# A change to a kernel

A Trainium2 kernel in raw Bass. Each change is traced through the code before it is run; then its result is given, and at the end why.

## The inputs

From the reference program:

~~~python
D_MODEL = 1024
BATCH = 1
SEQ = 512
DEPTH = 1
GRID_W = 64
CTX_LEN = 256
N_MIXERS = 4
EPS = 1e-6
N_MOD = 6
FNET_GROUPS = 4
FNET_GROUP_DIM = D_MODEL // FNET_GROUPS
NA_HEADS = 16
NA_HEAD_DIM = D_MODEL // NA_HEADS
NA_WIN_ROWS = 8
NA_WIN_COLS = 16
SG_CHUNK = 128
SG_GROUPS = 4
SG_DIM = D_MODEL
SG_GROUP_DIM = SG_DIM // SG_GROUPS
ATT_HEADS = 16
ATT_KV_HEADS = 4
ATT_GROUP = ATT_HEADS // ATT_KV_HEADS
ATT_HEAD_DIM = D_MODEL // ATT_HEADS
ATT_Q_BLOCK = 128
ROPE_THETA = 10000.0
FFN_DIM = 2816
FFN_CONV = 3
MIX_WIDTH = D_MODEL
RWKV_WIDTH = MIX_WIDTH // 2
POOL_WIDTH = MIX_WIDTH - RWKV_WIDTH
HEAD_SIZE = 64
N_HEADS = RWKV_WIDTH // HEAD_SIZE
D_DECAY_LORA = max(32, int(round(1.8 * RWKV_WIDTH ** 0.5 / 32)) * 32)
D_AAA_LORA = max(32, int(round(1.8 * RWKV_WIDTH ** 0.5 / 32)) * 32)
D_GATE_LORA = max(32, int(round(0.6 * RWKV_WIDTH ** 0.8 / 32)) * 32)
POOL_WINDOWS = (2, 4, 8, 16)
N_POOL_GROUPS = len(POOL_WINDOWS)
RWKV_COLS = sum(SPLIT_SIZES[:6])
def setup_inputs(seed=0):
    out = dict(first_inputs(seed))
    for name, value in second_inputs(seed + 1).items():
        if name != "x":
            out[name + "_2"] = value
    return out
def setup_inputs(seed=0):
    import zlib
    import numpy as np
    out = dict(_drawn_inputs(seed))
    spreads = {}
    factors = {'b_mod': 4.217,
     'g_norm_mix': 8.0,
     'g_norm_ffn': 7.515,
     'b_ffn_conv': 38.191,
     'w_lora_up_2': 7.835,
     'a0_2': 4.908,
     'ln_b_2': 8.0,
     'k_k_2': 3.08}
    for name, (base, spread) in spreads.items():
        noise = np.random.default_rng([zlib.crc32(name.encode()), seed]).standard_normal(out[name].shape)
        drawn = base * np.exp(spread * noise) if base else spread * noise
        out[name] = jnp.asarray(drawn.astype(out[name].dtype))
    for name, factor in factors.items():
        out[name] = (out[name] * factor).astype(out[name].dtype)
    return out
~~~

## The kernel

This version passes the check below. Parts that the changes do not touch are left out, as marked.

~~~python
from contextlib import ExitStack
import numpy as np
import concourse.bass as bass
from concourse import mybir
P = 128
T = 512
D = 1024
KT = D // P
F = 2816
FT = F // P
TT_ = T // P
FG = 256
NCOS = T // 2 + 2
NSIN = T // 2
NF = NCOS + NSIN
RW = 512
HS = 64
PAIRS = RW // P
CH = 64
NCH = T // CH
NCP = NCH // 2
EPS = 1e-6
GN_EPS = 64e-5
L2_EPS = 1e-12
KAPPA = float(np.exp(-0.5))
WINDOWS = (2, 4, 8, 16)
PADW = 16
LEVELS = (1, 2, 4, 8, 16, 32)
IN_STARTS_RW = [1536, 1600] + [s + P * p for p in range(PAIRS) for s in (512, 0, 1024)]
IN_STARTS = IN_STARTS_RW + [1696 + P * g for g in range(len(WINDOWS))]
U_DFT = 0
U_FNET = 1
# ... lines 33 to 36 left out
U_IN = U_DN1 + FT
U_OUT = U_IN + len(IN_STARTS)
U_UP2 = U_OUT + KT
U_DN2 = U_UP2 + 2 * FT
NU = U_DN2 + FT
RING = 4
AHEAD = 3
VEC = {}
NVEC = 0
# ... lines 46 to 51 left out
NCONST = 3 * P + len(WINDOWS) * PADW
NMASK = 4 * P + len(LEVELS) * P + P
INVERT = range(2, len(LEVELS) + 1)
LAST = len(LEVELS)
def fnet_bank(m):
    return 6 if m == 0 else (m - 1) % 4
class Buffers:
    def __init__(self, bank, MB, MK, planes, TT, T, U, X, AA, BT, KT, VT, MT, GH, S, RP, y, ysq, OV, sd):
        self.bank, self.MB, self.MK, self.planes, self.TT, self.T = bank, MB, MK, planes, TT, T
        self.U, self.X, self.AA, self.BT, self.KT, self.VT = U, X, AA, BT, KT, VT
        self.MT, self.GH, self.S, self.RP, self.y, self.ysq, self.OV, self.sd = MT, GH, S, RP, y, ysq, OV, sd
def _per_level(inner, outer):
    return [x.format(n=n) for n in INVERT for x in inner + (outer if n < LAST else [])]
PE_STEPS = (["tA", "tB", "tK", "tV"] + [f"L{i}" for i in range(NCP)] + [f"K{i}" for i in range(NCP)] + ["t1a", "t1b"]
            + _per_level(["U{n}a", "U{n}b", "D{n}a", "D{n}b"], ["t{n}a", "t{n}b"])
            + ["AV", "GHa", "GHb", "RP", "OV", "MTa", "MTb", "Na", "Nb"] + [f"S{c}" for c in range(1, NCH - 1)]
            + ["Y", "mean", "var"])
VE_STEPS = (["tB"] + [f"L{i}" for i in range(NCP)] + [f"K{i}" for i in range(NCP)] + ["D1a", "D1b", "t1b"]
            + _per_level(["D{n}a", "D{n}b"], ["t{n}b"])
            + ["GHb", "RP", "MTa", "MTb", "Na", "Nb"] + [f"S{c}" for c in range(1, NCH - 1)]
            + ["Y", "yc", "yn", "out"])
AC_STEPS = (["planes", "tA", "tK", "tV", "t1a"] + _per_level(["U{n}a", "U{n}b"], ["t{n}a"])
            + ["AV", "GHa", "OV", "sq", "sd", "affine"])
PO_STEPS = ["zero"] + [f"X{n}" for n in INVERT]
def at(steps, pair, name):
    return pair // 2 * len(steps) + steps.index(name) + 1
def in_turns(pair_program):
    for first in range(0, PAIRS, 2):
        for _ in zip(pair_program(first), pair_program(first + 1)):
            pass
def build(nc, a_vec, a_const, a_mask, a_x, a_xt, a_cs, a_wmod, a_w, a_lora, a_pool, out):
    f32, f32r = mybir.dt.float32, mybir.dt.float32r
    ACT = mybir.ActivationFunctionType
    ALU = mybir.AluOpType
    MUL, ADD, SUB, MAX = ALU.mult, ALU.add, ALU.subtract, ALU.max
    with ExitStack() as ctx:
        lo_edge = (nc.sbuf_base + 63) // 64 * 64
        place = [lo_edge]
        def reserve(n_floats):
            o = place[0]
            place[0] += (4 * n_floats + 31) // 32 * 32
            return o
        def view(name, shape, offset, dt=f32):
            return nc.alloc_sbuf_tensor_at(name, shape, dt, offset=offset)
        def fresh(name, shape, dt=f32):
            return view(name, shape, reserve(int(np.prod(shape[1:]))), dt)
        raw = fresh("raw", [P, RING, D])
        o_whi, o_wlo = reserve(RING * D), reserve(RING * D)
        w_hi = view("w_hi", [P, RING, D], o_whi, f32r)
        w_lo = view("w_lo", [P, RING, D], o_wlo, f32r)
        xT = fresh("xT", [P, KT, T])
        o_act = reserve(2 * KT * T)
        act_hi = view("act_hi", [P, KT, T], o_act, f32r)
        act_lo = view("act_lo", [P, KT, T], o_act + 4 * KT * T, f32r)
        o_hid = reserve(2 * FT * T)
# ... lines 107 to 123 left out
        def v(name, i=0, n=1):
            return vec[:, VEC[name] + i:VEC[name] + i + n]
        def mod(which, m):
            return mods[:, which * KT + m:which * KT + m + 1]
# ... lines 128 to 145 left out
        o_tb = o_misc + 4 * 4 * T
        def tiles(name, first, n=1):
            return view(name, [P, n, T], o_hid + 4 * T * first)
        rA, rR, rB, rK = (tiles(n, 4 * i, 4) for i, n in enumerate(("rA", "rR", "rB", "rK")))
        rV, rBonus, rG = tiles("rV", 16, 4), tiles("rBonus", 20, 4), tiles("rG", 24, 4)
        pooled = tiles("pooled", 28, 4)
# ... lines 152 to 157 left out
        w_pool = view("w_pool", [P, len(WINDOWS), P], o_tb + 4 * T)
        pool_a = view("pool_a", [P, PADW + T], o_misc)
        pool_b = view("pool_b", [P, PADW + T], o_hid + 4 * T * 42)
        pool_c = view("pool_c", [P, PADW + T], o_hid + 4 * T * 32)
        pchunk = fresh("pchunk", [P, PAIRS, NCH])
        assert place[0] <= nc.sbuf_usable_end, (place[0], nc.sbuf_usable_end)
        act_out = view("act_out", [P, KT, T], o_act)
        def half_set(n, **places):
            def w(name, shape):
                return view(f"{name}{n}", shape, places[name])
            return Buffers(
                MB=w("MB", [P, NCP, 4, P]), MK=w("MK", [P, NCP, 4, P]), planes=w("planes", [P, NCP, 4, P]), TT=w("TT", [P, NCP, 2, P]),
                T=w("T", [P, NCP, 2, P]), U=w("U", [P, NCP, 2, P]), X=w("X", [P, NCP, 2, P]), AA=w("AA", [P, NCP, 2, P]),
                BT=w("BT", [P, T]), KT=w("KT", [P, T]), VT=w("VT", [P, T]),
                MT=view(f"MT{n}", [P, NCH, P], places["planes"]), GH=view(f"GH{n}", [P, 2, 2 * NCP, HS], places["planes"] + 8 * T),
                S=view(f"S{n}", [P, NCH, P], places["U"]), RP=view(f"RP{n}", [P, T], places["X"]),
                y=view(f"y{n}", [P, T], places["T"]), ysq=view(f"ysq{n}", [P, T], places["T"] + 4 * T),
                OV=view(f"OV{n}", [P, T], places["AA"]), sd=view(f"sd{n}", [P, T], places["AA"] + 4 * T), bank=4 * n)
        t4 = 4 * T
        sets = [half_set(0, MB=o_act, MK=o_act + 4 * t4, planes=o_act + 8 * t4, TT=o_hid + 32 * t4, T=o_hid + 34 * t4, U=o_hid + 36 * t4,
                         X=o_hid + 38 * t4, AA=o_hid + 40 * t4, BT=o_act + 12 * t4, KT=o_act + 13 * t4, VT=o_act + 14 * t4),
                half_set(1, MB=o_whi, MK=o_whi + 4 * t4, planes=o_wlo, TT=o_wlo + 4 * t4, T=o_wlo + 6 * t4, U=o_hid + 42 * t4,
                         X=o_misc, AA=o_misc + 2 * t4, BT=o_misc + 4 * t4, KT=o_act + 15 * t4, VT=o_rstd)]
        mask4 = sumsq
        mask_lv = view("mask_lv", [P, len(LEVELS) + 1, P], o_acc)
        mask_bd = mask_lv[:, len(LEVELS), :]
        ps = ctx.enter_context(nc.psum_tensor("ps", [P, 8, T], f32))
        sems = {}
        def sem(name):
            if name not in sems:
                sems[name] = ctx.enter_context(nc.semaphore(name))
            return sems[name]
        raw_full = [sem(f"raw_full{i}") for i in range(RING)]
        wm_full = [sem(f"wm_full{i}") for i in range(3)]
        hi_done, lo_done = sem("hi_done"), sem("lo_done")
        unit_used = sem("unit_used")
        for n in ("loaded_vec", "loaded_const", "loaded_cs", "loaded_xt", "loaded_lora", "loaded_masks"):
            sem(n)
        tensor_step, vector_step, scalar_step, pool_step = ([sem(f"{e}_step{i}") for i in range(2)] for e in ("tensor", "vector", "scalar", "pool"))
        v_chain, a_chain = sem("v_chain"), sem("a_chain")
        block = ctx.enter_context(nc.Block())
        def step_waits(eng, p):
            def on(sems_, steps):
                return lambda name: eng.wait_ge(sems_[p % 2], at(steps, p, name))
            return on(tensor_step, PE_STEPS), on(vector_step, VE_STEPS), on(scalar_step, AC_STEPS), on(pool_step, PO_STEPS)
        def ffn_sems(s):
            return {n: sem(f"f{s}_{n}") for n in ("gate_read", "act_in", "silu", "val_read", "hid", "hid_hi", "hid_lo", "c1", "c2",
                                                  "down_tile", "x_new", "nx_hi", "nx_sq", "nx_lo", "nx_sum", "stat", "sd", "rstd")}
        @block.sync
        def _(sp):
# ... lines 208 to 211 left out
            sp.dma_start(const[:, :], a_const).then_inc(sem("loaded_const"), 16)
            def load_unit(u, slot, turn):
                sp.dma_start(raw[:, slot, :], a_w[u]).then_inc(raw_full[slot], 16)
            def load_wm(i):
                if i >= 3:
                    sp.wait_ge(sem("wm_used"), i - 2)
                sp.dma_start(wm_ring[:, i % 3, :], a_wmod[i]).then_inc(wm_full[i % 3], 16)
            u = 0
            for i in range(6 * KT):
# ... lines 221 to 223 left out
                if i in (10, 16, 17, 18) or (i > 19 and i % 3 == 0):
                    if u >= RING:
                        sp.wait_ge(lo_done, u - RING + 1)
                    load_unit(u, u % RING, 0)
                    u += 1
            def load_through(first, last):
                n = first
                while n % RING and n < last:
                    sp.wait_ge(lo_done, n - RING + 1)
                    load_unit(n, n % RING, 0)
                    n += 1
                turns = (last - n) // RING
                if turns > 1:
                    with sp.Fori(0, turns) as i:
                        for j in range(RING):
                            sp.wait_ge(lo_done, i * RING + (n + j - RING + 1))
                            sp.dma_start(raw[:, j, :], a_w[bass.ds(i * RING + (n + j), 1)].rearrange("a p n -> p (a n)")).then_inc(raw_full[j], 16)
                    n += turns * RING
                while n < last:
                    sp.wait_ge(lo_done, n - RING + 1)
                    load_unit(n, n % RING, 0)
                    n += 1
# ... lines 246 to 248 left out
            sp.dma_start(g_lora[:, :], a_lora[:, 2, :]).then_inc(sem("loaded_lora"), 16)
            sp.dma_start(w_pool[:, :, :], a_pool).then_inc(sem("loaded_lora"), 16)
            load_through(U_UP0 + 8, U_OUT + 2)
            sp.wait_ge(sem("za_read"), PAIRS)
            sp.wait_ge(sem("in_read"), len(IN_STARTS))
            sp.dma_start(mask4[:, :], a_mask[:, 0:4 * P]).then_inc(sem("loaded_masks"), 16)
            sp.dma_start(mask_lv[:, :, :], a_mask[:, 4 * P:].rearrange("p (l t) -> p l t", t=P)).then_inc(sem("loaded_masks"), 16)
# ... lines 256 to 261 left out
        def _(pool):
            def low(u, slot):
                pool.wait_ge(hi_done, u + 1)
                nc.gpsimd.tensor_tensor(w_lo[:, slot, :], raw[:, slot, :], w_hi[:, slot, :].bitcast(f32), SUB).then_inc(lo_done, 1)
            def low_through(first, last):
                assert first % RING == 0
                with pool.Fori(0, (last - first) // RING) as i:
                    for j in range(RING):
                        low(i * RING + (first + j), j)
                for u in range(first + (last - first) // RING * RING, last):
                    low(u, u % RING)
            low_through(0, U_OUT)
            u_next = U_OUT
            n_step = [0, 0]
            def pair(p):
                pe_did, ve_did, ac_did, _ = step_waits(pool, p)
                b = sets[p % 2]
                def did(name, ins):
                    n_step[p % 2] += 1
                    assert at(PO_STEPS, p, name) == n_step[p % 2]
                    ins.then_inc(pool_step[p % 2], 1)
                if p >= 2:
                    pool.wait_ge(vector_step[p % 2], at(VE_STEPS, p - 2, "out"))
                else:
                    pool.wait_ge(sem("in_done"), 1)
                for h in range(2):
                    other = slice((1 - h) * HS, (2 - h) * HS)
                    for k in (0, 2):
                        ins = nc.gpsimd.memset(b.planes[other, :, k + h, :], 0.0)
                        if (h, k) != (1, 2):
                            n_chain[0] += 1
                            ins.then_inc(sem("pool_chain"), 1)
                            pool.wait_ge(sem("pool_chain"), n_chain[0])
                did("zero", ins)
                yield
                for n in INVERT:
                    if n == 2:
                        ve_did(f"L{NCP - 1}")
                    else:
                        pe_did(f"U{n - 1}b")
                    for c in range(NCP):
                        ins = nc.gpsimd.tensor_tensor(b.X[:, c, :, :], b.MB[:, c, 0:2, :], mask_lv[:, n - 1:n, :].to_broadcast([P, 2, P]), MUL)
                        if c < NCP - 1:
                            n_chain[0] += 1
                            ins.then_inc(sem("pool_chain"), 1)
                    did(f"X{n}", ins)
                    yield
            n_chain = [0]
            pool.wait_ge(sem("loaded_masks"), 32)
            in_turns(pair)
            while u_next % RING:
                low(u_next, u_next % RING)
                u_next += 1
            low_through(u_next, NU)
        @block.scalar
        def _(act):
            def after(s, n):
                act.wait_ge(s, n)
            def high(u, slot, turn, first=False):
                act.wait_ge(raw_full[slot], 16 * (turn + 1))
                if not first:
                    act.wait_ge(unit_used, u - RING + 1)
                nc.scalar.activation(w_hi[:, slot, :], raw[:, slot, :], ACT.Copy).then_inc(hi_done, 1)
            def high_n(u):
                if u < NU:
                    high(u, u % RING, u // RING, u < RING)
            n_chain = [0]
            def chain(ins):
                n_chain[0] += 1
                ins.then_inc(a_chain, 1)
                act.wait_ge(a_chain, n_chain[0])
            after(sem("loaded_vec"), 16)
            nc.scalar.activation(c_silu, v("c", 0, KT), ACT.Silu).then_inc(sem("c_silu"), 1)
            for t in range(TT_):
                after(sem(f"loaded_x{t}"), 16)
                chain(nc.scalar.activation(junk[:, :], x_tok[:, t, :], ACT.Square, accum_out=x_ss[:, t:t + 1]))
            nc.scalar.activation(x_ss, x_ss, ACT.Sqrt, bias=v("eps"), scale=1.0 / D).then_inc(sem("x_sd"), 1)
            after(sem("loaded_cs"), 16)
            nc.scalar.activation(cs_hi, cs_raw[:, :, :].rearrange("p a b -> p (a b)"), ACT.Copy).then_inc(sem("cs_hi"), 1)
            after(sem("x_rstd"), 1)
            for t in range(TT_):
                nc.scalar.activation(xn_hi[:, t * D:(t + 1) * D], x_tok[:, t, :], ACT.Copy, scale=x_ss[:, t:t + 1]).then_inc(sem("xn_hi"), 1)
            after(sem("cs_lo"), 1)
            for m in range(KT):
                b = 2 * (m % 3)
                after(sem("seq_mm"), m + 1)
                nc.scalar.activation(y_raw[:, m, 0:NCOS], ps[:, b, 0:NCOS], ACT.Copy).then_inc(sem("y_raw"), 1)
                nc.scalar.activation(y_raw[:, m, NCOS:NF], ps[:, b + 1, 0:NSIN], ACT.Copy).then_inc(sem("y_raw"), 1)
            for u in range(AHEAD):
                high_n(u)
            after(sem("dc"), 1)
            nc.scalar.activation(y_hi.rearrange("p (m f) -> p m f", f=NF)[:, :, 0], y_dc, ACT.Copy).then_inc(sem("dc_hi"), 1)
            for m in range(KT):
                nc.scalar.activation(y_hi[:, m * NF + 1:(m + 1) * NF], y_raw[:, m, 1:NF], ACT.Copy, scale=gain[:, m:m + 1]).then_inc(sem("y_hi"), 1)
            high_n(AHEAD)
            for t in range(KT):
                after(sem("chan_mm"), t + 1)
                nc.scalar.activation(q_buf[:, t % 2, :], ps[:, 2 * (t % 3) + 1, 0:NSIN], ACT.Copy).then_inc(sem("q_new"), 1)
                after(sem("f_new"), t + 1)
                nc.scalar.activation(act_hi[:, t, :], f_buf[:, t % 2, :], ACT.Copy).then_inc(sem("f_hi"), 1)
            def squares(s_new, s_sq, m, dst, ready=None):
                after(s_new, m + 1)
                if ready is not None:
                    after(*ready)
                nc.scalar.activation(dst, xT[:, m, :], ACT.Square).then_inc(s_sq, 1)
# ... lines 367 to 369 left out
            def root(s_stat, s_sd):
                after(s_stat, 1)
                nc.scalar.activation(rstd[:, :], ps[:, 6, :], ACT.Sqrt, bias=v("eps"), scale=1.0 / D).then_inc(s_sd, 1)
            root(sem("x0_stat"), sem("x0_sd"))
            for m in range(KT):
                after(sem("t_new"), m + 1)
                if m >= 2:
                    after(sem("a_lo"), m - 1)
                nc.scalar.activation(a_buf[:, m % 2, :], t_buf[:, m % 2, :], ACT.Identity, bias=mod(SH2, m), scale=gain2[:, m:m + 1]).then_inc(sem("a_new"), 1)
                after(sem("a_new"), m + 1)
                nc.scalar.activation(act_hi[:, m, :], a_buf[:, m % 2, :], ACT.Copy).then_inc(sem("a_hi"), 1)
            def ffn(stage, u_up, u_dn):
                s = ffn_sems(stage)
                def up_pair(i, first):
                    for q in range(2):
                        j = 2 * i + q
                        for h in range(2):
                            off = u_up + 2 * q + h + AHEAD
                            high(4 * i + off, off % RING, i + off // RING)
                        if stage == 0:
                            act.wait_ge(unit_used, u_up + 2 * j + 1)
                            if not first:
                                act.wait_ge(s["hid_lo"], j - 1)
                            nc.scalar.activation(g_buf[:, q, :], ps[:, 2 * q, :], ACT.Identity, bias=b_conv(j), scale=tap(1, j)).then_inc(s["c1"], 1)
                        act.wait_ge(s["act_in"], j + 1)
                        nc.scalar.activation(g_buf[:, q, :], g_buf[:, q, :], ACT.Silu).then_inc(s["silu"], 1)
                        act.wait_ge(s["hid"], j + 1)
                        nc.scalar.activation(hid_hi[:, bass.ds(j * T, T)], g_buf[:, q, :], ACT.Copy).then_inc(s["hid_hi"], 1)
                up_pair(0, True)
                with act.Fori(1, FT // 2) as i:
                    up_pair(i, False)
                for kt in range(FT):
                    high_n(u_dn + kt + AHEAD)
            def b_conv(j):
                return vec[:, bass.ds(VEC["b_conv"] + j, 1)]
            def tap(k, j):
                return vec[:, bass.ds(VEC["conv"] + k * FT + j, 1)]
            def next_input(s, m, g):
                after(s["x_new"], m + 1)
                nc.scalar.activation(act_hi[:, m, :], xT[:, m, :], ACT.Copy, scale=v(g, m)).then_inc(s["nx_hi"], 1)
                nc.scalar.activation(sumsq[:, :] if m == 0 else sq_buf[:, m, :], xT[:, m, :], ACT.Square).then_inc(s["nx_sq"], 1)
            after(sem("wm_used"), 6 * KT)
# ... lines 412 to 414 left out
            for m in range(KT):
                after(s0["x_new"], m + 1)
                nc.scalar.activation(act_hi[:, m, :], xT[:, m, :], ACT.Copy, scale=g_both[:, m:m + 1]).then_inc(s0["nx_hi"], 1)
                nc.scalar.activation(sumsq[:, :] if m == 0 else sq_buf[:, m, :], xT[:, m, :], ACT.Square).then_inc(s0["nx_sq"], 1)
                nc.scalar.activation(sq_mid[:, m, :], xT[:, m, :], ACT.Square, scale=v("g_mid", m)).then_inc(s0["nx_sq"], 1)
            after(s0["stat"], 1)
            nc.scalar.activation(sumsq[:, :], ps[:, 6, :], ACT.Sqrt, bias=v("eps"), scale=1.0 / D).then_inc(s0["sd"], 1)
            after(sem("mid_ms"), 1)
            nc.scalar.activation(rstd[:, :], rstd[:, :], ACT.Sqrt).then_inc(sem("mid_sd"), 1)
# ... lines 424 to 428 left out
            for i in range(len(IN_STARTS)):
# ... lines 430 to 437 left out
                if 2 <= i < 2 + 3 * PAIRS and (i - 2) % 3 == 2:
# ... lines 439 to 444 left out
                    after(sem("in_read"), 3 + 3 * p)
                    nc.scalar.activation(sq[:, 0, :], pk[:, 0, :], ACT.Square, scale=v("k_k", p)).then_inc(sem("sq_ready"), 1)
                    after(sem("ss_mm"), p + 1)
                    nc.scalar.activation(nr[:, 0, :], ps[:, 6, :], ACT.Sqrt).then_inc(sem("nr_ready"), 1)
                    after(sem("cs_ready"), p + 1)
                    chain(nc.scalar.activation(iv[:, 0, :], cs[:, 0, :], ACT.Exp, scale=KAPPA))
                    chain(nc.scalar.activation(sg[:, 0, :], sg[:, 0, :], ACT.Exp, scale=-KAPPA))
                    nc.scalar.activation(cs[:, 0, :], cs[:, 0, :], ACT.Exp, scale=-KAPPA).then_inc(sem("exps"), 1)
                    after(sem("g_mm"), p + 1)
                    nc.scalar.activation(rG[:, p, :], ps[:, 7, :], ACT.Copy).then_inc(sem("g_read"), 1)
            n_step = [0, 0]
            def pair(p):
                pe_did, ve_did, ac_did, po_did = step_waits(act, p)
                b = sets[p % 2]
                def did(name, ins):
                    n_step[p % 2] += 1
                    assert at(AC_STEPS, p, name) == n_step[p % 2], name
                    ins.then_inc(scalar_step[p % 2], 1)
                def copy(name, dst, bank, *pattern, **sizes):
                    pe_did(name)
                    src = ps[:, b.bank + bank, :]
                    did(name, nc.scalar.activation(dst, src.rearrange(*pattern, **sizes) if pattern else src, ACT.Copy))
                def squares_out(name, dst, half, bank):
                    copy(name, dst[:, slice(0, 2) if half == "a" else slice(2, 4), :, :], bank, "q (c h t) -> q c h t", c=2, h=2)
# ... lines 469 to 489 left out
                        squares_out(f"t{n}a", b.T, "a", 2)
                        yield
                copy("AV", b.AA[:, :, :, HS:P], 2, "q (c h k) -> q c h k", c=NCP, h=2)
                yield
                copy("GHa", b.GH[:, :, 0:4, :], 0, "q (s g k) -> q g s k", s=4, g=2)
                yield
                copy("OV", b.OV[:, :], 2)
                yield
                yield
                for _ in range(1, NCH - 1):
                    yield
                yield
                ve_did("yc")
                did("sq", nc.scalar.activation(b.ysq[:, :], b.y[:, :], ACT.Square))
                yield
                pe_did("var")
                did("sd", nc.scalar.activation(b.sd[:, :], ps[:, b.bank + 1, :], ACT.Sqrt, bias=v("gn_eps"), scale=1.0 / HS))
                yield
                ve_did("yn")
                did("affine", nc.scalar.activation(b.y[:, :], b.y[:, :], ACT.Identity, bias=v("ln_b", p), scale=v("ln_w", p)))
                yield
            in_turns(pair)
            for q in range(2):
                act.wait_ge(vector_step[q], at(VE_STEPS, PAIRS - 2 + q, "out"))
            for u in range(U_OUT, U_OUT + AHEAD):
                high_n(u)
            for p in range(PAIRS):
                nc.scalar.activation(act_hi[:, p, :], rG[:, p, :], ACT.Copy).then_inc(sem("mix_hi"), 1)
            for g in range(len(WINDOWS)):
                after(sem("pool_mm"), g + 1)
                nc.scalar.activation(act_hi[:, PAIRS + g, :], ps[:, g, :], ACT.Copy, scale=v("pool_scale", g)).then_inc(sem("pool_hi"), 1)
            for m in range(KT):
                high_n(U_OUT + m + AHEAD)
                squares(sem("x2_new"), sem("x2_sq"), m, sumsq[:, :] if m == 0 else sq_buf[:, m, :])
            for m in range(KT):
                nc.scalar.activation(act_hi[:, m, :], xT[:, m, :], ACT.Copy, scale=v("g_ffn2", m)).then_inc(sem("x2_hi"), 1)
            root(sem("x2_stat"), sem("x2_sd"))
            ffn(2, U_UP2, U_DN2)
            s2 = ffn_sems(2)
            for m in range(KT):
                squares(s2["x_new"], s2["nx_sq"], m, sumsq[:, :] if m == 0 else sq_buf[:, m, :])
            root(s2["stat"], s2["sd"])
        @block.vector
        def _(ve):
            after = ve.wait_ge
            count = {}
            def chain(ins, name=None):
                s = v_chain if name is None else sem(name)
                count[name] = count.get(name, 0) + 1
                ins.then_inc(s, 1)
                ve.wait_ge(s, count[name])
            def tt(o, a, b, op, name=None):
                chain(nc.vector.tensor_tensor(o, a, b, op), name)
            def stt(o, a, s, b, op0, op1, name=None):
                chain(nc.vector.scalar_tensor_tensor(o, a, s, b, op0, op1), name)
            def tsc(o, a, s1, s2, op0, op1, name=None):
                chain(nc.vector.tensor_scalar(o, a, s1, s2, op0, op1), name)
            after(sem("x_sd"), 1)
# ... lines 548 to 554 left out
            def wm(i):
                vv, k = divmod(i, KT)
                after(wm_full[i % 3], 16 * (i // 3 + 1))
                if k == 0:
                    if vv:
                        after(sem("mod_mm"), vv)
                    tsc(mod_acc[:, :], wm_ring[:, i % 3, :], c_silu[:, 0:1], None, MUL, ALU.bypass, "wm_used")
                else:
                    stt(mod_acc[:, :], wm_ring[:, i % 3, :], c_silu[:, k:k + 1], mod_acc[:, :], MUL, ADD, "wm_used")
            def mod_out(vv):
                after(sem("mod_mm"), vv + 1)
                tt(mods[:, vv * KT:(vv + 1) * KT], ps[:, 7, vv * KT:(vv + 1) * KT], v("b_mod", vv * KT, KT), ADD, "mod_read")
# ... lines 567 to 580 left out
            def f_low(t):
                after(sem("f_hi"), t + 1)
                tt(act_lo[:, t, :], f_buf[:, t % 2, :], act_hi[:, t, :].bitcast(f32), SUB, "f_lo")
# ... lines 584 to 610 left out
            def inverse(s_sd, name):
                after(s_sd, 1)
                ve.wait_ge(s_sd, 1)
                chain(nc.vector.reciprocal(rstd[:, :], rstd[:, :]), name)
            inverse(sem("x0_sd"), "x0_rstd")
            def a_low(m):
                after(sem("a_hi"), m + 1)
                tt(act_lo[:, m, :], a_buf[:, m % 2, :], act_hi[:, m, :].bitcast(f32), SUB, "a_lo")
# ... lines 619 to 627 left out
            def ffn(stage, u_up):
                s = ffn_sems(stage)
                def tap(k, j):
                    return vec[:, bass.ds(VEC["conv"] + k * FT + j, 1)]
                def up_pair(i, first):
                    for q in range(2):
                        j = 2 * i + q
                        gate, val, g, u_ = ps[:, 2 * q, :], ps[:, 2 * q + 1, :], g_buf[:, q, :], u_buf[:, q, :]
                        if stage == 0:
                            ve.wait_ge(s["c1"], j + 1)
                            nc.vector.scalar_tensor_tensor(g[:, 1:T], gate[:, 0:T - 1], tap(0, j), g[:, 1:T], MUL, ADD).then_inc(s["c2"], 1)
                            ve.wait_ge(s["c2"], j + 1)
                            nc.vector.scalar_tensor_tensor(g[:, 0:T - 1], gate[:, 1:T], tap(2, j), g[:, 0:T - 1], MUL, ADD).then_inc(s["act_in"], 1)
                            ve.wait_ge(s["silu"], j + 1)
                            ve.wait_ge(unit_used, u_up + 2 * j + 2)
                            nc.vector.tensor_tensor(g, val, g, MUL).then_inc(s["hid"], 1)
                        else:
                            ve.wait_ge(unit_used, u_up + 2 * j + 1)
                            if not first:
                                ve.wait_ge(s["hid_lo"], j - 1)
                            nc.vector.tensor_tensor(g, gate, rstd[:, :], MUL).then_inc(s["act_in"], 1)
                            ve.wait_ge(unit_used, u_up + 2 * j + 2)
                            nc.vector.tensor_tensor(u_, val, rstd[:, :], MUL).then_inc(s["val_read"], 1)
                            ve.wait_ge(s["silu"], j + 1)
                            ve.wait_ge(s["val_read"], j + 1)
                            nc.vector.tensor_tensor(g, g, u_, MUL).then_inc(s["hid"], 1)
                        ve.wait_ge(s["hid_hi"], j + 1)
                        nc.vector.tensor_tensor(hid_lo[:, bass.ds(j * T, T)], g, hid_hi[:, bass.ds(j * T, T)].bitcast(f32), SUB).then_inc(s["hid_lo"], 1)
                up_pair(0, True)
                if stage == 0:
                    mod_out(GT2)
                if stage == 1:
                    ve.wait_ge(ffn_sems(0)["sd"], 1)
                    chain(nc.vector.reciprocal(sumsq[:, :], sumsq[:, :]))
                    for m in range(KT):
                        stt(xT[:, m, :], xT[:, m, :], v("g_mid", m), sumsq[:, :], MUL, MUL)
                with ve.Fori(1, FT // 2) as i:
                    up_pair(i, False)
                ve.wait_ge(s["hid_lo"], FT)
# ... lines 667 to 669 left out
                def low(m):
                    after(s["nx_hi"], m + 1)
                    stt(act_lo[:, m, :], xT[:, m, :], gains[:, m:m + 1], act_hi[:, m, :].bitcast(f32), MUL, SUB, f + "nx_lo")
# ... lines 673 to 706 left out
            def shifted(i, dst):
                after(unit_used, U_IN + i + 1)
                pad = pads[:, i % 2, :]
                tt(pad[:, 1:T + 1], ps[:, i % 4, :], rstd[:, :], MUL)
                tt(diff[:, :], pad[:, 0:T], pad[:, 1:T + 1], SUB)
                stt(dst, diff[:, :], v("mu", i), pad[:, 1:T + 1], MUL, ADD, "in_read")
# ... lines 713 to 753 left out
            ve.sem_inc(sem("in_done"), 1)
            after(sem("loaded_masks"), 32)
            n_step = [0, 0]
            def pair(p):
                pe_did, ve_did, ac_did, po_did = step_waits(ve, p)
                b = sets[p % 2]
                def did(name, ins):
                    n_step[p % 2] += 1
                    assert at(VE_STEPS, p, name) == n_step[p % 2], name
                    ins.then_inc(vector_step[p % 2], 1)
                def bank(k, n=1):
                    return ps[:, b.bank + k, :]
                def bank4(k):
                    return bank(k).rearrange("q (c h t) -> q c h t", c=2, h=2)
# ... lines 768 to 796 left out
                did("GHb", nc.vector.tensor_copy(b.GH[:, :, 4:8, :], bank(1).rearrange("q (s g k) -> q g s k", s=4, g=2)))
# ... lines 798 to 815 left out
                    pe_did(f"S{c}")
                    ve_did("Nb")
                    did(f"S{c}", nc.vector.scalar_tensor_tensor(b.S[:, c, :], bank((c + 1) % 2)[:, 0:P], pchunk[:, p, c:c + 1], b.S[:, c, :], MUL, ADD))
                    yield
                ac_did("OV")
                pe_did("Y")
                chain(nc.vector.tensor_copy(b.y[:, 0:CH], b.OV[:, 0:CH]))
                did("Y", nc.vector.tensor_tensor(b.y[:, CH:T], bank(3)[:, CH:T], b.OV[:, CH:T], ADD))
                yield
                pe_did("mean")
                ve_did("Y")
                did("yc", nc.vector.scalar_tensor_tensor(b.y[:, :], bank(0), -1.0 / HS, b.y[:, :], MUL, ADD))
                yield
                ac_did("sd")
                chain(nc.vector.reciprocal(b.sd[:, :], b.sd[:, :]))
                did("yn", nc.vector.tensor_tensor(b.y[:, :], b.y[:, :], b.sd[:, :], MUL))
                yield
                ac_did("affine")
                chain(nc.vector.tensor_tensor(b.y[:, :], b.y[:, :], rBonus[:, p, :], ADD))
                did("out", nc.vector.tensor_tensor(rG[:, p, :], b.y[:, :], rG[:, p, :], MUL))
                yield
            in_turns(pair)
            for p in range(PAIRS):
                after(sem("mix_hi"), p + 1)
                tt(act_lo[:, p, :], rG[:, p, :], act_hi[:, p, :].bitcast(f32), SUB, "mix_lo")
            for g in range(len(WINDOWS)):
                after(sem("pool_hi"), g + 1)
                stt(act_lo[:, PAIRS + g, :], ps[:, g, :], v("pool_scale", g), act_hi[:, PAIRS + g, :].bitcast(f32), MUL, SUB, "pool_lo")
            for m in range(KT):
                after(unit_used, U_OUT + m + 1)
                tt(xT[:, m, :], ps[:, m % 4, :], xT[:, m, :], ADD, "x2_new")
                if m:
                    after(sem("x2_sq"), m + 1)
                    tt(sumsq[:, :], sumsq[:, :], sq_buf[:, m, :], ADD, "x2_sum")
            for m in range(KT):
                after(sem("x2_hi"), m + 1)
                stt(act_lo[:, m, :], xT[:, m, :], v("g_ffn2", m), act_hi[:, m, :].bitcast(f32), MUL, SUB, "x2_lo")
            inverse(sem("x2_sd"), "x2_rstd")
            ffn(2, U_UP2)
            next_x(2, 0.5, None)
            for m in range(KT):
                stt(act_out[:, m, :], xT[:, m, :], v("g_last", m), rstd[:, :], MUL, MUL, "y_out")
        @block.tensor
        def _(pe):
            after = pe.wait_ge
            def three(o, wh, wl, xh, xl, start, stop):
                nc.tensor.matmul(o, wh, xh, start=start, stop=False)
                nc.tensor.matmul(o, wh, xl, start=False, stop=False)
                return nc.tensor.matmul(o, wl, xh, start=False, stop=stop)
            def blk(slot, b):
                return w_hi[:, slot, b * P:(b + 1) * P], w_lo[:, slot, b * P:(b + 1) * P]
            def mod_columns(vv):
                after(sem("wm_used"), KT * (vv + 1))
                for m in range(KT):
                    last = nc.tensor.matmul(ps[:, 7, vv * KT + m:vv * KT + m + 1], mod_acc[:, m * P:(m + 1) * P], ones[:, 0:1], start=True, stop=True)
                last.then_inc(sem("mod_mm"), 1)
# ... lines 872 to 899 left out
            pe.sem_inc(unit_used, 1)
            def unit_by_output(u, slot, bank, ready=None):
                after(lo_done, u + 1)
                for k in range(KT):
                    if ready is not None:
                        after(ready, k + 1)
                    last = three(ps[:, bank, :], *blk(slot, k), act_hi[:, k, :], act_lo[:, k, :], k == 0, k == KT - 1)
                last.then_inc(unit_used, 1)
            for m in range(KT):
                if m >= 4:
# ... lines 910 to 916 left out
            def stat(s_sum, n, s_stat, bank=6, sums=sumsq[:, :]):
                after(s_sum, n)
                nc.tensor.matmul(ps[:, bank, :], ones, sums, start=True, stop=True).then_inc(s_stat, 1)
            stat(sem("x0_sum"), KT - 1, sem("x0_stat"))
            def ffn(stage, u_up, u_dn, ready, mid):
                s = ffn_sems(stage)
                def up_pair(i, first):
                    for q in range(2):
                        j = 2 * i + q
                        for h in range(2):
                            off = u_up + 2 * q + h
                            if not first:
                                if stage == 0:
                                    pe.wait_ge(s["act_in"] if h == 0 else s["hid"], j - 1)
                                else:
                                    pe.wait_ge(s["act_in"] if h == 0 else s["val_read"], j - 1)
                            unit_by_output(4 * i + off, off % RING, 2 * q + h, ready if first and q == 0 and h == 0 else None)
                        if first and q == 0:
                            mid()
                up_pair(0, True)
                with pe.Fori(1, FT // 2) as i:
                    up_pair(i, False)
                def down(kt, u, slot, x, start, stop, signal=True):
                    after(lo_done, u + 1)
                    after(s["hid_lo"], kt + 1)
                    for m in range(KT):
                        last = three(ps[:, m, :], *blk(slot, m), hid_hi[:, x], hid_lo[:, x], start, stop)
                    last.then_inc(unit_used, 1)
                after(lo_done, u_dn + 1)
                for m in (4, 5, 6, 7, 0, 1, 2, 3):
                    if m == 0:
                        after(s["hid"], FT)
                    last = three(ps[:, m, :], *blk(u_dn % RING, m), hid_hi[:, 0:T], hid_lo[:, 0:T], True, False)
                last.then_inc(unit_used, 1)
                for kt in range(1, 4):
                    down(kt, u_dn + kt, (u_dn + kt) % RING, slice(kt * T, (kt + 1) * T), False, False)
                with pe.Fori(1, (FT - 2) // 4) as i:
                    for j in range(4):
                        down(4 * i + j, 4 * i + (u_dn + j), (u_dn + j) % RING, bass.ds((4 * i + j) * T, T), False, False)
                after(lo_done, u_dn + FT)
                after(s["hid_lo"], FT)
                for m in range(KT):
                    for kt in (FT - 2, FT - 1):
                        x = slice(kt * T, (kt + 1) * T)
                        last = three(ps[:, m, :], *blk((u_dn + kt) % RING, m), hid_hi[:, x], hid_lo[:, x], False, kt == FT - 1)
                    last.then_inc(s["down_tile"], 1)
                after(s["down_tile"], KT)
                pe.sem_inc(unit_used, 2)
            ffn(0, U_UP0, U_DN0, sem("a_lo"), lambda: mod_columns(GT2))
            s0, s1, s2 = (ffn_sems(i) for i in range(3))
            def mid_stats():
                after(s0["x_new"], KT)
                stat(s0["nx_sum"], KT - 1, s0["stat"])
                stat(sem("mid_sum"), KT - 1, sem("mid_stat"), 7, sq_mid[:, 0, :])
# ... lines 971 to 1004 left out
            after(sem("in_done"), 1)
            n_step = [0, 0]
            def pair(p):
                _, ve_did, ac_did, po_did = step_waits(pe, p)
                b = sets[p % 2]
                def did(name, ins):
                    n_step[p % 2] += 1
                    assert at(PE_STEPS, p, name) == n_step[p % 2], name
                    ins.then_inc(tensor_step[p % 2], 1)
                def bank(k):
                    return ps[:, b.bank + k, :]
                if p >= 2:
                    pe.wait_ge(vector_step[p % 2], at(VE_STEPS, p - 2, "out"))
                for k, (name, src) in enumerate((("tA", rA), ("tB", rB), ("tK", rK), ("tV", rV))):
                    for c in range(NCP):
# ... lines 1020 to 1032 left out
                def systems(half):
                    c0 = 0 if half == "a" else 2
                    return [(c, h, slice(((c - c0) * 2 + h) * P, ((c - c0) * 2 + h + 1) * P)) for c in (c0, c0 + 1) for h in range(2)]
                def flip(n, k0):
                    for k, half in enumerate("ab"):
                        ve_did(f"D{n}{half}")
                        for c, h, o in systems(half):
                            last = nc.tensor.transpose(bank(k0 + k)[:, o], b.TT[:, c, h, :], ident)
                        did(f"t{n}{half}", last)
# ... lines 1042 to 1100 left out
                        last = nc.tensor.matmul(o, b.KT[r, cp * P:(cp + 1) * P], b.VT[r, cp * P:(cp + 1) * P], start=False, stop=True)
                    did(f"N{half}", last)
                yield
                ve_did("Nb")
                for c in range(1, NCH - 1):
                    if c > 1:
                        ve_did(f"S{c - 1}")
                    did(f"S{c}", nc.tensor.matmul(bank((c + 1) % 2)[:, 0:P], b.MT[:, c, :], b.S[:, c - 1, :], start=True, stop=True))
                    yield
                ve_did(f"S{NCH - 2}")
                for c in range(1, NCH):
                    last = nc.tensor.matmul(bank(3)[:, c * CH:(c + 1) * CH], b.S[:, c - 1, :], b.RP[:, c * CH:(c + 1) * CH], start=True, stop=True)
                did("Y", last)
                yield
                ve_did("Y")
                did("mean", nc.tensor.matmul(bank(0), bones, b.y[:, :], start=True, stop=True))
                yield
                ac_did("sq")
                did("var", nc.tensor.matmul(bank(1), bones, b.ysq[:, :], start=True, stop=True))
                yield
                yield
            in_turns(pair)
            for g in range(len(WINDOWS)):
                for q in range(2):
                    pe.wait_ge(vector_step[q], at(VE_STEPS, PAIRS - 2 + q, "out"))
                nc.tensor.matmul(ps[:, g, :], w_pool[:, g, :], pooled[:, g, :], start=True, stop=True).then_inc(sem("pool_mm"), 1)
            after(sem("mix_lo"), PAIRS)
            after(sem("pool_lo"), len(WINDOWS))
            for m in range(KT):
                if m >= 4:
                    after(sem("x2_new"), m - 3)
                unit_by_output(U_OUT + m, (U_OUT + m) % RING, m % 4)
            after(sem("x2_new"), KT)
            ffn(2, U_UP2, U_DN2, sem("x2_lo"), lambda: stat(sem("x2_sum"), KT - 1, sem("x2_stat")))
            after(s2["x_new"], KT)
            stat(s2["nx_sum"], KT - 1, s2["stat"])
def _columns(a):
    return np.asarray(a).reshape(-1, P).T
def _by_output(w):
    return w.reshape(KT, P, -1, P).transpose(2, 1, 0, 3).reshape(-1, P, D)
def _tables():
    l = np.arange(T)
    cos_k, sin_k = np.arange(NCOS), np.arange(NSIN)
    cs = np.concatenate([np.cos(2 * np.pi * (np.outer(l, cos_k) % T) / T), np.sin(2 * np.pi * (np.outer(l, sin_k) % T) / T)], 1)
    cs[:, NCOS] = 0.0
    cs = cs.reshape(TT_, P, NF).transpose(1, 0, 2)
    c = np.arange(FG)
    ang = 2 * np.pi * (np.outer(c, c) % FG) / FG
    norm = 1.0 / np.sqrt(T * FG)
    chan = np.stack([np.cos(ang) * norm, np.sin(ang) * norm]).reshape(2, 2, P, 2, P).transpose(2, 0, 1, 3, 4).reshape(P, D)
    i = np.arange(P)
    inv = np.stack([1.0 / np.minimum(np.arange(PADW) + 1, w) for w in WINDOWS]).reshape(1, -1).repeat(P, 0)
    const = np.concatenate([np.eye(P), np.ones((P, P)), (i[:, None] // HS == i // HS) * 1.0, inv], 1)
    s, t = i[:, None], i[None, :]
    same = s // CH == t // CH
# ... lines 1156 to 1159 left out
def kernel(**inputs):
# ... lines 1161 to 1174 left out
    def gated(a, b):
        return np.stack([_by_output(a), _by_output(b)], 1).reshape(-1, P, D)
# ... lines 1177 to 1195 left out
    args = [nc.dram_tensor(k, a.shape, mybir.dt.from_np(a.dtype), kind="ExternalInput").ap() for k, a in arrays.items()]
    result = nc.dram_tensor("result", (D, T), mybir.dt.float32, kind="ExternalOutput").ap()
# ... lines 1198 to 1201 left out
~~~

## The check

Each version is built for the chip and then run in the instruction-level simulator with its race detector on. The run must end, and the outputs must be finite and agree with the reference within bounds. A version can fail by a data race, a semaphore race, a deadlock, NaN or inf, wrong values, a read of memory that it has not written, or a refusal by the build. The simulator fills memory that was never written with NaN and refuses most reads of bytes that still belong to an earlier tile.

## Change 1, to the kernel above

~~~diff
--- before.py
+++ after.py
@@ -75,10 +75,20 @@
 PO_STEPS = ["zero"] + [f"X{n}" for n in INVERT]
 def at(steps, pair, name):
     return pair // 2 * len(steps) + steps.index(name) + 1
-def in_turns(pair_program):
-    for first in range(0, PAIRS, 2):
-        for _ in zip(pair_program(first), pair_program(first + 1)):
-            pass
+LAG = 14
+def in_turns(pair_program, closing):
+    def lane(q):
+        for p in range(q, PAIRS, 2):
+            yield from pair_program(p)
+    even, odd, after_even = lane(0), lane(1), closing()
+    for _ in range(LAG):
+        next(even)
+    for _ in even:
+        next(odd)
+    for _ in odd:
+        next(after_even, None)
+    for _ in after_even:
+        pass
 def build(nc, a_vec, a_const, a_mask, a_x, a_xt, a_cs, a_wmod, a_w, a_lora, a_pool, out):
     f32, f32r = mybir.dt.float32, mybir.dt.float32r
     ACT = mybir.ActivationFunctionType
@@ -176,7 +186,7 @@
         t4 = 4 * T
         sets = [half_set(0, MB=o_act, MK=o_act + 4 * t4, planes=o_act + 8 * t4, TT=o_hid + 32 * t4, T=o_hid + 34 * t4, U=o_hid + 36 * t4,
                          X=o_hid + 38 * t4, AA=o_hid + 40 * t4, BT=o_act + 12 * t4, KT=o_act + 13 * t4, VT=o_act + 14 * t4),
-                half_set(1, MB=o_whi, MK=o_whi + 4 * t4, planes=o_wlo, TT=o_wlo + 4 * t4, T=o_wlo + 6 * t4, U=o_hid + 42 * t4,
+                half_set(1, MB=o_whi, MK=o_whi + 4 * t4, planes=o_wlo, TT=o_wlo + 6 * t4, T=o_wlo + 4 * t4, U=o_hid + 42 * t4,
                          X=o_misc, AA=o_misc + 2 * t4, BT=o_misc + 4 * t4, KT=o_act + 15 * t4, VT=o_rstd)]
         mask4 = sumsq
         mask_lv = view("mask_lv", [P, len(LEVELS) + 1, P], o_acc)
@@ -284,6 +294,8 @@
                     pool.wait_ge(vector_step[p % 2], at(VE_STEPS, p - 2, "out"))
                 else:
                     pool.wait_ge(sem("in_done"), 1)
+                if n_step[1 - p % 2]:
+                    pool.wait_ge(pool_step[1 - p % 2], n_step[1 - p % 2])
                 for h in range(2):
                     other = slice((1 - h) * HS, (2 - h) * HS)
                     for k in (0, 2):
@@ -294,7 +306,8 @@
                             pool.wait_ge(sem("pool_chain"), n_chain[0])
                 did("zero", ins)
                 yield
-                for n in INVERT:
+                yield
+                def joining(n):
                     if n == 2:
                         ve_did(f"L{NCP - 1}")
                     else:
@@ -305,10 +318,27 @@
                             n_chain[0] += 1
                             ins.then_inc(sem("pool_chain"), 1)
                     did(f"X{n}", ins)
-                    yield
+                joining(INVERT[0])
+                yield
+                for n in INVERT:
+                    yield
+                    if n < LAST:
+                        joining(n + 1)
+                        yield
+                    yield
+                for _ in range(4 + NCH + 4):
+                    yield
+            def closing():
+                nonlocal u_next
+                for waits in ((tensor_step, PE_STEPS, "GHb"), (tensor_step, PE_STEPS, f"S{NCH - 2}"), (tensor_step, PE_STEPS, f"S{NCH - 2}"), (vector_step, VE_STEPS, "out")):
+                    steps, names, name = waits
+                    yield
+                    pool.wait_ge(steps[1], at(names, PAIRS - 1, name))
+                    low(u_next, u_next % RING)
+                    u_next += 1
             n_chain = [0]
             pool.wait_ge(sem("loaded_masks"), 32)
-            in_turns(pair)
+            in_turns(pair, closing)
             while u_next % RING:
                 low(u_next, u_next % RING)
                 u_next += 1
@@ -508,16 +538,28 @@
                 ve_did("yn")
                 did("affine", nc.scalar.activation(b.y[:, :], b.y[:, :], ACT.Identity, bias=v("ln_b", p), scale=v("ln_w", p)))
                 yield
-            in_turns(pair)
-            for q in range(2):
-                act.wait_ge(vector_step[q], at(VE_STEPS, PAIRS - 2 + q, "out"))
-            for u in range(U_OUT, U_OUT + AHEAD):
-                high_n(u)
-            for p in range(PAIRS):
+            def mix_hi(p):
                 nc.scalar.activation(act_hi[:, p, :], rG[:, p, :], ACT.Copy).then_inc(sem("mix_hi"), 1)
-            for g in range(len(WINDOWS)):
-                after(sem("pool_mm"), g + 1)
-                nc.scalar.activation(act_hi[:, PAIRS + g, :], ps[:, g, :], ACT.Copy, scale=v("pool_scale", g)).then_inc(sem("pool_hi"), 1)
+            def closing():
+                act.wait_ge(vector_step[0], at(VE_STEPS, PAIRS - 2, "out"))
+                mix_hi(0)
+                yield
+                act.wait_ge(vector_step[1], at(VE_STEPS, PAIRS - 3, "out"))
+                mix_hi(1)
+                yield
+                mix_hi(2)
+                yield
+                for g in range(len(WINDOWS)):
+                    after(sem("pool_mm"), g + 1)
+                    nc.scalar.activation(act_hi[:, PAIRS + g, :], ps[:, g, :], ACT.Copy, scale=v("pool_scale", g)).then_inc(sem("pool_hi"), 1)
+                    yield
+                act.wait_ge(tensor_step[1], at(PE_STEPS, PAIRS - 1, "OV"))
+                for u in range(U_OUT, U_OUT + AHEAD):
+                    high_n(u)
+                    yield
+            in_turns(pair, closing)
+            act.wait_ge(vector_step[1], at(VE_STEPS, PAIRS - 1, "out"))
+            mix_hi(PAIRS - 1)
             for m in range(KT):
                 high_n(U_OUT + m + AHEAD)
                 squares(sem("x2_new"), sem("x2_sq"), m, sumsq[:, :] if m == 0 else sq_buf[:, m, :])
@@ -834,13 +876,22 @@
                 chain(nc.vector.tensor_tensor(b.y[:, :], b.y[:, :], rBonus[:, p, :], ADD))
                 did("out", nc.vector.tensor_tensor(rG[:, p, :], b.y[:, :], rG[:, p, :], MUL))
                 yield
-            in_turns(pair)
-            for p in range(PAIRS):
+            def mix_lo(p):
                 after(sem("mix_hi"), p + 1)
                 tt(act_lo[:, p, :], rG[:, p, :], act_hi[:, p, :].bitcast(f32), SUB, "mix_lo")
-            for g in range(len(WINDOWS)):
+            def pool_lo(g):
                 after(sem("pool_hi"), g + 1)
                 stt(act_lo[:, PAIRS + g, :], ps[:, g, :], v("pool_scale", g), act_hi[:, PAIRS + g, :].bitcast(f32), MUL, SUB, "pool_lo")
+            def closing():
+                for p in range(PAIRS - 1):
+                    yield
+                    mix_lo(p)
+                for g in range(len(WINDOWS) - 1):
+                    yield
+                    pool_lo(g)
+            in_turns(pair, closing)
+            pool_lo(len(WINDOWS) - 1)
+            mix_lo(PAIRS - 1)
             for m in range(KT):
                 after(unit_used, U_OUT + m + 1)
                 tt(xT[:, m, :], ps[:, m % 4, :], xT[:, m, :], ADD, "x2_new")
@@ -1119,17 +1170,25 @@
                 did("var", nc.tensor.matmul(bank(1), bones, b.ysq[:, :], start=True, stop=True))
                 yield
                 yield
-            in_turns(pair)
-            for g in range(len(WINDOWS)):
-                for q in range(2):
-                    pe.wait_ge(vector_step[q], at(VE_STEPS, PAIRS - 2 + q, "out"))
-                nc.tensor.matmul(ps[:, g, :], w_pool[:, g, :], pooled[:, g, :], start=True, stop=True).then_inc(sem("pool_mm"), 1)
-            after(sem("mix_lo"), PAIRS)
-            after(sem("pool_lo"), len(WINDOWS))
+            def closing():
+                pe.wait_ge(vector_step[0], at(VE_STEPS, PAIRS - 2, "out"))
+                for g in range(len(WINDOWS)):
+                    nc.tensor.matmul(ps[:, g, :], w_pool[:, g, :], pooled[:, g, :], start=True, stop=True).then_inc(sem("pool_mm"), 1)
+                    yield
+            in_turns(pair, closing)
+            after(sem("pool_lo"), len(WINDOWS) - 1)
             for m in range(KT):
                 if m >= 4:
                     after(sem("x2_new"), m - 3)
-                unit_by_output(U_OUT + m, (U_OUT + m) % RING, m % 4)
+                u, slot = U_OUT + m, (U_OUT + m) % RING
+                after(lo_done, u + 1)
+                for k in (0, 1, 2, 4, 5, 6, 7, 3):
+                    if m == 0 and k < PAIRS:
+                        after(sem("mix_lo"), k + 1)
+                    if m == 0 and k == KT - 1:
+                        after(sem("pool_lo"), len(WINDOWS))
+                    last = three(ps[:, m % 4, :], *blk(slot, k), act_hi[:, k, :], act_lo[:, k, :], k == 0, k == PAIRS - 1)
+                last.then_inc(unit_used, 1)
             after(sem("x2_new"), KT)
             ffn(2, U_UP2, U_DN2, sem("x2_lo"), lambda: stat(sem("x2_sum"), KT - 1, sem("x2_stat")))
             after(s2["x_new"], KT)
~~~

### Trace

1. Hunks in order.
 - `in_turns` gains `closing` and `LAG = 14`: even lane (pairs 0, 2) leads odd lane (1, 3).
 - Set 1 swaps `TT` (now `o_wlo + 6*t4`) and `T` (now `o_wlo + 4*t4`).
 - Pool: a new wait on the other `pool_step`; `joining`; placeholder yields; `closing` with four `low` calls.
 - Scalar: `closing` with `mix_hi(0..2)`, four pool copies (banks 0-3), three `high_n`.
 - Vector: `closing` with `mix_lo(0..2)`, `pool_lo(0..2)`; the last of each follows.
 - Tensor: four pool matmuls in `closing`; output unit reordered over k, with waits `mix_lo` and `pool_lo`.

2. Scheduler. With L yields per pair, 14 `next(even)` run, then 2L-14 even steps each with one odd step, then 14 odd steps each with one closing step. Odd still has 14 yields when even ends, so `next(odd)` cannot raise. Scalar's printed tail is AV, GHa, OV, one blank, six S, Y, sq, sd, affine: 4+6+4 = 14. Closing therefore starts after AV of pair 3. Parts of `pair` are left out for tensor, vector and scalar, so their L is not formed; but on every engine closing begins only after pair 2 is fully issued.

3. Pool count: 1+1+1, then 4*3+2 = 14, then 16, total 33; X6 falls on step 14. Could a total unlike the other engines' reorder work into a deadlock? Pool order is X6 of pair 0, zero of pair 1; pair 1's X6 is at even index 28, before pair 2's zero at 34; pair 2's X6 at index 47, pair 3's zero paired with 48. Each wait (`U{n-1}b`, `out` of p-2) belongs to work that other engines issue without needing the later pool item. The trailing yields issue nothing. No cycle appears.

4. New pool wait, pair 1: `n_step[0]` is 6, so `pool_step[0] >= 6`, met by X6 just issued. Pair 3: 12. The increment is already issued on the same queue, so it completes. `pool_chain` waits use the exact total of all counted increments, including the X ones.

5. Sizes: t4 = 2 KiB; `w_hi` and `w_lo` slots are 4 KiB = 2*t4. Unit numbers: four lines are left out between `U_FNET` and `U_IN`. Taking eight FNET units and two 44+22 blocks gives U_UP0 = 9, U_DN1 = 119, U_IN = 141, U_OUT = 159, slot 3. Units 159..162 then go to slots 3, 0, 1, 2; the four waits in pool `closing` fit exactly this order.

6. Does `low` overwrite live set-1 data?
 - 159, slot 3, offset 6..8*t4: `TT`. It waits for GHb, and inside `low` for `hi_done` 160, which scalar gives only after OV of pair 3.
 - 160, slot 0: `MT` (4 KiB). It waits for S6, whose matmul is the last printed reader of `b.MT`.
 - 161, slot 1: `GH` at `planes + 8*T` = 4 KiB in. S6 follows `ve_did("Nb")`, so RP, MT and N are done.
 - 162, slot 2: `T`, holding `y` and `ysq`. It waits for vector `out` of pair 3, the last reader of `y`.
 The swap is what moves `y` to slot 2 and `TT` to slot 3.

7. Scalar `high_n(159..161)` writes `w_hi` slots 3, 0, 1: second half of `MK`, all of `MB`. It waits for tensor `OV`. The bodies of RP, OV and MT are left out; by name and step order RP and OV precede this point, and the printed end of N reads `KT` and `VT`. No printed line reads MB or MK later. Slot 2 (162) follows `out`.

8. `mix_hi(0..2)` writes `act_hi` 0..2 at `o_act`, set 0's `MB`; the pool copies write 4..7, set 0's `MK`. Is set 0 free? `act.wait_ge(vector_step[0], at(VE_STEPS, PAIRS - 2, "out"))` precedes all of them; `out` follows affine, var and everything before. `rG[:, 1, :]` has its own wait on `out` of pair 1.

9. `act_lo` is `o_act + 8*t4` on: rows 0..3 are set 0 planes, 4, 5, 6 are its BT, KT, VT, and row 7 (`+15*t4`) is set 1's `KT`. Vector writes rows 0..2 and 4..6 inside closing. `pool_lo(3)`, row 7, stands after `in_turns`, past `out` of pair 3, hence past N. That closes the most dangerous overlap.

10. PSUM. Pool matmuls use banks 0-3 after `out` of pair 2, while pair 3 uses banks 4-7. Scalar reads bank g after `pool_mm` g+1; vector reads it after `pool_hi` g+1. The output unit m=0 writes bank 0 after `pool_lo >= 3`; banks 1 and 2 are free by then as well. Bank 3 is first written at m=3, after `pool_lo >= 4` at m=0, k=7. `PSUM_COLLISION`, which the Trainium skill's PSUM page ties to two engines on one bank and quadrant, is avoided.

11. Accumulation order k = 0,1,2,4,5,6,7,3: start on k=0, stop on k=3, the last. k=0..2 wait `mix_lo` 1..3; 4..6 are covered by `pool_lo >= 3`; 7 by 4; 3 by `mix_lo` 4. Each waits for the low part, which itself waited for the high part. The three-product group stays within one bank, one open group.

12. Deadlock in closing. Vector's `mix_lo(0)` needs scalar closing 1, after AV; `mix_lo(2)` needs scalar closing 3, after OV, which needs vector's earlier RP step at most. `pool_lo(0)` needs scalar closing 4 and `pool_mm` 1 from tensor closing 1. Tensor's wait there is on vector `out` of pair 2, issued before vector's closing. Pool sits in `low(159)` until `hi_done` 160, but has no work left for pair 3. `low(162)` needs `high_n(162)`, which follows `mix_hi(3)` and `out`; tensor's var precedes its output units. Every chain ends.

13. Tail counts: after four lows `u_next` is 163, the `while` does one more, 164 is a multiple of 4, so the `assert` in `low_through` holds. `unit_used` for 162 needs 159, already reached. `nonlocal u_next` names a variable of the enclosing engine function. The load of 163 needs `lo_done` 160, which arrives; the sync lines around it are left out.

14. Weighing: no printed line breaks. The riskiest new access is the early overwrite of set 1 by `high_n` and `low`, closed by the OV, S6 and `out` waits, with left-out readers of MB and MK as the residual doubt. The forecast is a pass.

Verdict before the run: it passes the check (chance of passing: 82 in 100).

### Result

The version passed the check.

## Why change 1 passed

A near version failed with a data race:

~~~text
RaceCondition: Serialization hazard (Pool instruction with Q7 core 4 writing SBUF partitions 64-79 then Pool instruction with Q7 core 0 writing SBUF partitions 64-79): the earlier instruction is Pool instruction #226 and engine Pool is only synchronized with Pool instructions through #222 when the current instruction issues; two Q7 cores both reading, or both writing, the same 16 SBUF partitions at the same time can corrupt data and hang the Pool engine (seen on trn2 hardware). Make the Pool engine wait for the earlier instruction's completion before it issues the current one.
Earlier instruction:
[cut]
~~~

From that version to this one:

~~~diff
--- before.py
+++ after.py
@@ -295,4 +295,6 @@
                 else:
                     pool.wait_ge(sem("in_done"), 1)
+                if n_step[1 - p % 2]:
+                    pool.wait_ge(pool_step[1 - p % 2], n_step[1 - p % 2])
                 for h in range(2):
                     other = slice((1 - h) * HS, (2 - h) * HS)
~~~

The easiest place to break is the order on Pool. With `LAG = 14`, pair 0 takes 14 steps and its fourteenth issues `X6`, four multiplies that each cover all 128 partitions. The next Pool compute work is pair 1's "zero", whose first memset takes `other` = partitions 64 to 127. Counted from the operand's start (a settled fact), its core 0 writes 64-79, which core 4 writes in `X6`.

The Trainium skill (GPSIMD) states that consecutive Pool instructions are no barrier between Q7 cores; the message adds the rule on two cores writing the same 16 partitions. For pair 1 the other wait is `pool.wait_ge(sem("in_done"), 1)`, met long before. The added `pool.wait_ge(pool_step[1 - p % 2], n_step[1 - p % 2])` asks for 6: one "zero" and five X steps. It covers `X6`.

The near version lacks only that wait, and its message reports core 4, then core 0, on 64-79. Instruction #226 is likely the last multiply of `X6`, #222 the last of `X5`: four per level.

In the starting kernel both zeros came before any X. Pair 2's zero waited for vector `out` of pair 0, likely behind pair 1's D6 work on the vector queue, which needs `X6`.

The trace in hindsight. The deciding place is step 4: it counts 6 and 12 correctly and shows that the wait is met, but only as a deadlock question. It does not ask what the wait protects, and no step examines the Q7 cores. Step 3 supplied the needed fact, that `X6` falls on step 14, directly before pair 1's zero. Step 14 placed the main risk in the weight slots instead.

Step 5 rested on a guess for the unit numbers, and step 7 on left-out bodies for the readers of MB and MK. In this run the pass settles the doubts about those overwrites and about the tail order for the checker, not for the chip.

To carry over. When a change reorders Pool instructions, compare each one with every earlier Pool instruction that Pool is not yet synchronized with and whose operands start at different partitions: map cores from each start, and look for a wait or an explicit drain that covers the earlier instruction's completion.
